# Rotary embedding: the half-swap moves from a TensorE permutation matmul to partition-shifted ScalarE copies from PSUM to PSUM

A Trainium2 kernel in raw Bass, reviewed for correctness before it was run.

## The reference

~~~python
import jax, jax.numpy as jnp
from jax import lax
import numpy as np
D_MODEL = 1024
BATCH = 1
SEQ = 256
DEPTH = 2
CHUNK = 64
HEAD_DIM = 64
N_Q_HEADS = D_MODEL // HEAD_DIM
GQA_GROUP = 8
N_KV_HEADS = N_Q_HEADS // GQA_GROUP
WINDOW = 128
WIN_CHUNKS = WINDOW // CHUNK
ROPE_THETA = 10000.0
CONV_CHANNELS = D_MODEL
CONV_WIDTH = 31
D_FF = 2816
FFN_CONV_WIDTH = 3
EPS = 1e-5
NEG_INF = -1e30
ATTN_W = N_Q_HEADS * HEAD_DIM
KV_W = N_KV_HEADS * HEAD_DIM
IN_PROJ = ATTN_W + 2 * KV_W + 2 * CONV_CHANNELS + 2 * D_MODEL
SPLITS = (ATTN_W, ATTN_W + KV_W, ATTN_W + 2 * KV_W, ATTN_W + 2 * KV_W + 2 * CONV_CHANNELS)
kernel_name = 'hybrid_swa_sink_conformer_conv_convffn'
def rmsnorm(x, g):
    xf = x.astype(jnp.float32)
    y = xf * lax.rsqrt(jnp.mean(xf * xf, axis=-1, keepdims=True) + EPS)
    return (y * g.astype(jnp.float32)).astype(x.dtype)
def layernorm(x, g, b):
    xf = x.astype(jnp.float32)
    mu = jnp.mean(xf, axis=-1, keepdims=True)
    xc = xf - mu
    y = xc * lax.rsqrt(jnp.mean(xc * xc, axis=-1, keepdims=True) + EPS)
    return (y * g.astype(jnp.float32) + b.astype(jnp.float32)).astype(x.dtype)
def rope_tables(positions):
    inv_freq = ROPE_THETA ** (-jnp.arange(0, HEAD_DIM, 2, dtype=jnp.float32) / HEAD_DIM)
    ang = positions.astype(jnp.float32)[..., None] * inv_freq
    return jnp.cos(ang), jnp.sin(ang)
def apply_rope(t, cos, sin):
    tf = t.astype(jnp.float32)
    t1, t2 = jnp.split(tf, 2, axis=-1)
    c = cos[:, :, None, :]
    s = sin[:, :, None, :]
    return jnp.concatenate([t1 * c - t2 * s, t2 * c + t1 * s], axis=-1).astype(t.dtype)
def causal_dwconv(x, w, b):
    k = w.shape[0]
    y = lax.conv_general_dilated(
        x, w[:, None, :].astype(x.dtype), window_strides=(1,), padding=[(k - 1, 0)],
        dimension_numbers=('NWC', 'WIO', 'NWC'), feature_group_count=x.shape[-1])
    return y + b
def _shift_chunks(t, o):
    if o == 0:
        return t
    pad = jnp.zeros_like(t[:, :o])
    return jnp.concatenate([pad, t[:, :-o]], axis=1)
def sliding_window_sink_attention(q, k, v, sinks):
    B, S = q.shape[0], q.shape[1]
    n_chunks = S // CHUNK
    offsets = list(range(WIN_CHUNKS - 1, -1, -1))
    qc = q.reshape(B, n_chunks, CHUNK, N_KV_HEADS, GQA_GROUP, HEAD_DIM)
    kc = k.reshape(B, n_chunks, CHUNK, N_KV_HEADS, HEAD_DIM)
    vc = v.reshape(B, n_chunks, CHUNK, N_KV_HEADS, HEAD_DIM)
    kb = jnp.concatenate([_shift_chunks(kc, o) for o in offsets], axis=2)
    vb = jnp.concatenate([_shift_chunks(vc, o) for o in offsets], axis=2)
    scale = HEAD_DIM ** -0.5
    s = jnp.einsum('bcqkgd,bcjkd->bckgqj', qc, kb).astype(jnp.float32) * scale
    key_chunk_off = jnp.repeat(jnp.array(offsets, dtype=jnp.int32), CHUNK)
    valid = (jnp.arange(n_chunks, dtype=jnp.int32)[:, None] - key_chunk_off[None, :]) >= 0
    s = jnp.where(valid[None, :, None, None, None, :], s, NEG_INF)
    sink = sinks.astype(jnp.float32).reshape(N_KV_HEADS, GQA_GROUP)[None, None, :, :, None, None]
    m = jnp.maximum(jnp.max(s, axis=-1, keepdims=True), sink)
    p = jnp.exp(s - m)
    denom = jnp.sum(p, axis=-1, keepdims=True) + jnp.exp(sink - m)
    probs = (p / denom).astype(v.dtype)
    o = jnp.einsum('bckgqj,bcjkd->bcqkgd', probs, vb)
    return o.reshape(B, S, ATTN_W)
def setup_inputs(seed: int = 0) -> dict:
    key = jax.random.key(seed)
    ks = jax.random.split(key, 20)
    f32 = jnp.float32
    def nrm(k, shape, scale):
        return jax.random.normal(k, shape, f32) * scale
    x = jax.random.normal(ks[0], (BATCH, SEQ, D_MODEL), f32)
    stream_offset = jax.random.randint(ks[1], (BATCH,), 0, 64, dtype=jnp.int32) * CHUNK
    positions = stream_offset[:, None] + jnp.arange(SEQ, dtype=jnp.int32)[None, :]
    return {
        'x': x,
        'positions': positions,
        'attn_norm_g': 1.0 + nrm(ks[2], (DEPTH, D_MODEL), 0.02),
        'w_in': nrm(ks[3], (DEPTH, D_MODEL, IN_PROJ), D_MODEL ** -0.5),
        'attn_sinks': nrm(ks[4], (DEPTH, N_Q_HEADS), 0.5),
        'w_attn_o': nrm(ks[5], (DEPTH, ATTN_W, D_MODEL), ATTN_W ** -0.5),
        'conv_dw_w': nrm(ks[6], (DEPTH, CONV_WIDTH, CONV_CHANNELS), CONV_WIDTH ** -0.5),
        'conv_dw_b': nrm(ks[7], (DEPTH, CONV_CHANNELS), 0.02),
        'conv_ln_g': 1.0 + nrm(ks[8], (DEPTH, CONV_CHANNELS), 0.02),
        'conv_ln_b': nrm(ks[9], (DEPTH, CONV_CHANNELS), 0.02),
        'w_conv_o': nrm(ks[10], (DEPTH, CONV_CHANNELS, D_MODEL), CONV_CHANNELS ** -0.5),
        'w_out': nrm(ks[11], (DEPTH, D_MODEL, D_MODEL), D_MODEL ** -0.5),
        'ffn_norm_g': 1.0 + nrm(ks[12], (DEPTH, D_MODEL), 0.02),
        'w_ffn_up': nrm(ks[13], (DEPTH, D_MODEL, 2 * D_FF), D_MODEL ** -0.5),
        'ffn_dw_w': nrm(ks[14], (DEPTH, FFN_CONV_WIDTH, 2 * D_FF), FFN_CONV_WIDTH ** -0.5),
        'ffn_dw_b': nrm(ks[15], (DEPTH, 2 * D_FF), 0.02),
        'w_ffn_down': nrm(ks[16], (DEPTH, D_FF, D_MODEL), D_FF ** -0.5),
        'final_norm_g': 1.0 + nrm(ks[17], (D_MODEL,), 0.02),
    }
def reference(x, positions, attn_norm_g, w_in, attn_sinks, w_attn_o, conv_dw_w, conv_dw_b,
              conv_ln_g, conv_ln_b, w_conv_o, w_out, ffn_norm_g, w_ffn_up, ffn_dw_w,
              ffn_dw_b, w_ffn_down, final_norm_g):
    B, S = x.shape[0], x.shape[1]
    cos, sin = rope_tables(positions)
    for l in range(DEPTH):
        h = rmsnorm(x, attn_norm_g[l])
        proj = h @ w_in[l]
        q, k, v, conv_in, gate_logits = jnp.split(proj, SPLITS, axis=-1)
        q = apply_rope(q.reshape(B, S, N_Q_HEADS, HEAD_DIM), cos, sin)
        k = apply_rope(k.reshape(B, S, N_KV_HEADS, HEAD_DIM), cos, sin)
        v = v.reshape(B, S, N_KV_HEADS, HEAD_DIM)
        y_attn = sliding_window_sink_attention(q, k, v, attn_sinks[l]) @ w_attn_o[l]
        ca, cb = jnp.split(conv_in, 2, axis=-1)
        u = ca * jax.nn.sigmoid(cb)
        u = causal_dwconv(u, conv_dw_w[l], conv_dw_b[l])
        u = jax.nn.silu(layernorm(u, conv_ln_g[l], conv_ln_b[l]))
        y_conv = u @ w_conv_o[l]
        g_attn, g_conv = jnp.split(gate_logits, 2, axis=-1)
        merged = jax.nn.sigmoid(g_attn) * y_attn + jax.nn.sigmoid(g_conv) * y_conv
        x = x + merged @ w_out[l]
        h = rmsnorm(x, ffn_norm_g[l])
        up = causal_dwconv(h @ w_ffn_up[l], ffn_dw_w[l], ffn_dw_b[l])
        gt, val = jnp.split(up, 2, axis=-1)
        x = x + (jax.nn.silu(gt) * val) @ w_ffn_down[l]
    return rmsnorm(x, final_norm_g)
_drawn_inputs = setup_inputs
def setup_inputs(seed=0):
    import zlib
    import numpy as np
    out = dict(_drawn_inputs(seed))
    spreads = {}
    factors = {'attn_norm_g': 4.548,
     'attn_sinks': 8.0,
     'conv_dw_b': 2.673,
     'conv_ln_g': 4.945,
     'conv_ln_b': 5.633,
     'ffn_norm_g': 2.891,
     'ffn_dw_b': 2.8,
     'final_norm_g': 2.871}
    for name, (base, spread) in spreads.items():
        noise = np.random.default_rng([zlib.crc32(name.encode()), seed]).standard_normal(out[name].shape)
        drawn = base * np.exp(spread * noise) if base else spread * noise
        out[name] = __import__('jax').numpy.asarray(drawn.astype(out[name].dtype))
    for name, factor in factors.items():
        out[name] = (out[name] * factor).astype(out[name].dtype)
    return out
~~~

## The kernel before

This version passed the check below.

Parts that the change does not touch are left out, as marked.

~~~python
import concourse.bass as bass
from concourse import mybir
from contextlib import ExitStack
DEPTH, D_MODEL, SEQ = 2, 1024, 256
CHUNK, HEAD_DIM, N_HEADS, N_KV = 64, 64, 16, 2
CONV_WIDTH, D_FF = 31, 2816
THETA, EPS = 10000.0, 1e-5
P = 128
NT = D_MODEL // P
T = SEQ
FT = D_FF // P
N_CHUNKS = SEQ // CHUNK
N_PAIRS = N_HEADS // 2
GROUPS = N_CHUNKS * N_KV
GROUP_PAIRS = N_PAIRS // N_KV
BLOCKS = 16
UNIT = BLOCKS * P
RING = 3
U_GLU, U_KV, U_Q, U_GATE = 0, 8, 9, 13
U_AO, U_CO, U_OUT, U_FFN = 21, 25, 29, 33
FFN_STEPS = FT // 2
UNITS = U_FFN + 3 * FFN_STEPS
AHEAD = 2
PIECES = 4
PIECE = UNIT // PIECES
POOL_PIECES = (4, 4, 2)
WARMUPS = 18
USES = UNITS // RING
PA_G, PA_CB, PA_LG, PA_LB, PA_FG = 0, 8, 16, 24, 32
PA_CW = 40
PA_SINK = PA_CW + NT * CONV_WIDTH
PA_FW = PA_SINK + N_PAIRS
NPAR = PA_FW + 2 * FT * 4
C_FREQ, C_EPS, C_HALFPI, C_GAIN, C_SWAP, C_ID = 0, 1, 2, 4, 20, 148
NCONST, NEARLY = 276, 20
TAPS = CONV_WIDTH
CONV_STEPS = TAPS * NT // 2
ROUNDING = 1.5 * 2.0 ** 23
PI_BELOW = 3.1415925
ANGLE_SCALES = (2 ** 20, 2 ** 10, 1)
TABLE_STEPS = 4 + 5 * len(ANGLE_SCALES)
def pi_parts(scale):
    import numpy as np
    rest, parts = np.float64(2 * np.pi * scale), []
    for _ in range(2):
        unit = 2.0 ** (np.floor(np.log2(rest)) - 11)
        parts.append(float(np.floor(rest / unit) * unit))
        rest = rest - parts[-1]
    return parts + [float(np.float32(rest))]
def hybrid_encoder(nc, x_in, pos_in, const_in, par_in, gf_in, w_in, y_out):
    f32, f32r, i32 = mybir.dt.float32, mybir.dt.float32r, mybir.dt.int32
    ALU, ACT, AX = mybir.AluOpType, mybir.ActivationFunctionType, mybir.AxisListType
    ctx = ExitStack()
    with ctx:
        def sb(name, shape, dt=f32):
            return ctx.enter_context(nc.sbuf_tensor(name, shape, dt))
        def pb(name):
            return ctx.enter_context(nc.psum_tensor(name, [P, 2, T], f32))
        def sem(name):
            return ctx.enter_context(nc.semaphore(name))
# ... lines 61 to 67 left out
        fh, fl = oh[:, 0:4, :], ol[:, 0:4, :]
        const = sb("const", [P, NCONST])
        ones = sb("ones", [P, P])
        par_all = sb("par_all", [P, DEPTH * NPAR])
# ... lines 72 to 74 left out
        cv = sb("cv", [P, NT, T])
        gate = sb("gate", [P, 2, NT, T])
        qk = sb("qk", [P, 4096])
        qr = qk[0:HEAD_DIM, :].rearrange("p (i c o t) -> p i c o t", i=N_PAIRS, c=N_CHUNKS, o=2)
        sq = qk[:, 0:2048].rearrange("p (n t) -> p n t", n=NT)
        h32 = qk[:, 2048:4096].rearrange("p (n t) -> p n t", n=NT)
        fbuf = qk[:, 2048:4096].rearrange("p (a n t) -> p a n t", a=2, n=4)
        kvraw = sb("kvraw", [P, 2, T])
        kr = sb("kr", [HEAD_DIM, N_KV, T])
        vwin = sb("vwin", [P, N_CHUNKS, P])
        probs = [sb(f"probs{i}", [P, GROUP_PAIRS, P]) for i in range(2)]
        probsT = [sb(f"probsT{i}", [P, GROUP_PAIRS, P]) for i in range(2)]
        top = sb("top", [P, GROUPS, GROUP_PAIRS, 2])
        less_top = sb("less_top", [P, GROUPS, GROUP_PAIRS, 2])
        mass = sb("mass", [P, GROUPS, GROUP_PAIRS, 2])
        whole, share = sb("whole", [P, GROUPS, GROUP_PAIRS]), sb("share", [P, GROUPS, GROUP_PAIRS])
        lnv, rstd = sb("lnv", [P, T]), sb("rstd", [P, T])
        qraw = [gate[:, 0, 4 + 2 * i:6 + 2 * i, :] for i in range(2)]
        rope_a = gate[:, 1, 4:6, :]
        up = gate[:, 0, 0:4, :].rearrange("p (a n) t -> p a n t", a=2)
        pos_i, turns = probs[0][:, 0:2, :].bitcast(i32), probsT[0][:, 2:4, :]
        ang, aabs = sb("ang", [P, 2, P])[:, :, :], sb("aabs", [P, 2, P])[:, :, :]
        pu = [pb(f"pu{s}") for s in range(RING)]
        ps = [pb(f"ps{i}") for i in range(2)]
        pt, po, pc = pb("pt"), pb("po"), pb("pc")
        down = [ps[0], ps[1], pt, pc]
        swish = [pt, pc]
        outputs = po[:, 0, :].rearrange("p (b t) -> p b t", b=GROUP_PAIRS)
        raw_in = [sem(f"raw_in{s}") for s in range(RING)]
        piece_in = [[sem(f"piece_in{s}_{p}") for p in range(PIECES)] for s in range(RING)]
        hi_ready = [sem(f"hi_ready{s}") for s in range(RING)]
        lo_ready = [sem(f"lo_ready{s}") for s in range(RING)]
        unit_done = [sem(f"unit_done{s}") for s in range(RING)]
        x_in_s = [sem(f"x_in{p}") for p in range(NT // 2)]
        c_in, matrices_in, pos_s, gf_in_s = sem("const_in"), sem("matrices_in"), sem("pos_in"), sem("gf_in")
        par_in_s = [sem(f"par_in{l}") for l in range(DEPTH)]
        copied, x_kept, glu_scaled, late_low = sem("copied"), sem("x_kept"), sem("glu_scaled"), sem("late_low")
        setup, table, act_table = sem("setup"), sem("table"), sem("act_table")
        par_ready, pad_zero = sem("par_ready"), sem("pad_zero")
        sq_ready, stat_done, ln_done, rstd_ready = sem("sq_ready"), sem("stat_done"), sem("ln_done"), sem("rstd_ready")
        h32_ready, hh_ready, hl_ready, x_ready = sem("h32_ready"), sem("hh_ready"), sem("hl_ready"), sem("x_ready")
        glu_tanh, u_ready, conv_step = sem("glu_tanh"), sem("u_ready"), sem("conv_step")
        kv_raw, q_raw, rot_done, rope_ab, rope_done = sem("kv_raw"), sem("q_raw"), sem("rot_done"), sem("rope_ab"), sem("rope_done")
        vt_done, v_ready = sem("vt_done"), sem("v_ready")
        s_done, mx_step, exp_done, den_step, p_ready = sem("s_done"), sem("mx_step"), sem("exp_done"), sem("den_step"), sem("p_ready")
        tr_done, pt_ready, pv_done, oh_ready, ol_ready = sem("tr_done"), sem("pt_ready"), sem("pv_done"), sem("oh_ready"), sem("ol_ready")
        xc_ready, t_ready, silu_ready, uh_ready, ul_ready = sem("xc_ready"), sem("t_ready"), sem("silu_ready"), sem("uh_ready"), sem("ul_ready")
        gate_ready, m_step = sem("gate_ready"), sem("m_step")
        down_zero, down_done, up_ready, f_conv0, f_tap, f_silu, f_ready, fh_ready, fl_ready = [
            sem(n) for n in ("down_zero", "down_done", "up_ready", "f_conv0", "f_tap", "f_silu", "f_ready", "fh_ready", "fl_ready")]
        y_ready, y_out_s = sem("y_ready"), sem("y_out")
        def uses(l, u):
            return l * USES + u // RING
        def finished(l, u):
            return uses(l, u) + 1
# ... lines 130 to 133 left out
        def result_read(l, u):
            if u < U_KV:
                return u_ready, l * NT + u + 1
            if u < U_GATE:
                return rope_ab, l * 10 + 2 * (u - U_KV) + 1
            if u < U_AO:
                return gate_ready, l * NT + u - U_GATE + 1
# ... lines 141 to 144 left out
            return x_ready, l * 8 + u - U_OUT + 1
        block = ctx.enter_context(nc.Block())
        @block.sync
        def _(sp):
            def load_unit(s, at):
                sp.dma_start(raw[s][:, :], w_in[at, :, :].rearrange("a p n -> p (a n)")).then_inc(raw_in[s], 16)
            def load_piece(s, p):
                at = slice(p * PIECE, (p + 1) * PIECE)
                sp.dma_start(raw[s][:, at], w_in[s:s + 1, :, at].rearrange("a p n -> p (a n)")).then_inc(piece_in[s][p], 16)
            for p in range(NT // 2):
# ... lines 155 to 160 left out
            for p in range(PIECES):
                load_piece(2, p)
            sp.dma_start(const[:, NEARLY:], const_in[:, NEARLY:]).then_inc(matrices_in, 16)
            for r in range(1, DEPTH * USES):
                for s in range(RING):
# ... lines 166 to 197 left out
        def _(act):
            A = nc.scalar.activation
            act.dma_start(const[:, 0:NEARLY], const_in[:, 0:NEARLY]).then_inc(c_in, 16)
            def split_high(l, s, n):
                act.wait_ge(raw_in[s], (l * USES + n) * 16)
                act.wait_ge(unit_done[s], l * USES + n)
                A(whi[s][:, :], raw[s][:, :], ACT.Copy).then_inc(hi_ready[s], 1)
            def next_high(l, u):
                if u + RING < UNITS:
                    split_high(l, (u + RING) % RING, (u + RING) // RING)
            def high_piece(s, p):
                at = slice(p * PIECE, (p + 1) * PIECE)
                act.wait_ge(piece_in[s][p], 16)
                A(whi[s][:, at], raw[s][:, at], ACT.Copy).then_inc(hi_ready[s], 1)
            def load_roots():
                act.preload_act_table_set("natural_log_exp_and_others")
            def inverse_root(bank, stats, roots, out):
                act.wait_ge(stat_done, stats)
                A(lnv[:, :], bank, ACT.Ln, bias=const[:, C_EPS:C_EPS + 1]).then_inc(ln_done, 1)
                act.wait_ge(ln_done, roots)
                A(out, lnv[:, :], ACT.Exp, scale=-0.5).then_inc(rstd_ready, 1)
            def gained_high(l, p, src):
                for t in (2 * p, 2 * p + 1):
                    gain = const[:, C_GAIN + l * NT + t:C_GAIN + l * NT + t + 1]
                    last = A(uh[:, t, :], src[:, t % 2, :], ACT.Copy, scale=gain)
                last.then_inc(uh_ready, 1)
            def high_pair(high, ready, before, p, src):
                act.wait_ge(h32_ready, before + 2 * p + 2)
                A(high[:, 2 * p:2 * p + 2, :], src, ACT.Copy).then_inc(ready, 1)
            def square(p):
                A(sq[:, 2 * p:2 * p + 2, :], x[:, 2 * p:2 * p + 2, :], ACT.Square).then_inc(sq_ready, 1)
# ... lines 229 to 248 left out
            for l in range(DEPTH):
# ... lines 250 to 254 left out
                for i in range(NT):
                    u = U_GLU + i
                    if i == 0:
                        act.wait_ge(glu_scaled, l + 1)
                    else:
                        act.wait_ge(unit_done[u % RING], finished(l, u))
                    if i >= 2:
                        act.wait_ge(u_ready, l * NT + i - 1)
                    A(kvraw[:, i % 2, :], pu[u % RING][:, 1, :], ACT.Tanh, scale=0.5).then_inc(glu_tanh, 1)
                    if i == NT - 1 and l == 0:
                        act.wait_ge(table, TABLE_STEPS)
                        A(sin[:, :], ang, ACT.Sin).then_inc(act_table, 1)
                        A(cos[:, :], aabs, ACT.Sin, scale=-1.0, bias=const[:, C_HALFPI:C_HALFPI + 1]).then_inc(act_table, 1)
                    next_high(l, u)
                u = U_KV
                act.wait_ge(unit_done[u % RING], finished(l, u))
                act.wait_ge(u_ready, l * NT + NT)
                A(kvraw[:, 0, :], pu[u % RING][:, 0, :], ACT.Copy, scale=HEAD_DIM ** -0.5)
                A(kvraw[:, 1, :], pu[u % RING][:, 1, :], ACT.Copy).then_inc(kv_raw, 1)
                next_high(l, u)
                for i in range(4):
                    u = U_Q + i
                    act.wait_ge(unit_done[u % RING], finished(l, u))
                    if i >= 2:
                        act.wait_ge(rope_done, l * 10 + 2 * i)
                    A(qraw[i % 2], pu[u % RING][:, :, :], ACT.Copy).then_inc(q_raw, 1)
                    if i == 1:
                        act.wait_ge(vt_done, l + 1)
                        A(vwin[0:CHUNK, 0, :], po[0:CHUNK, 0, 0:P], ACT.Copy).then_inc(v_ready, 1)
                        A(vwin[:, 1:N_CHUNKS, :], po[:, :, :].rearrange("p a (b t) -> p (a b) t", t=P)[:, 1:N_CHUNKS, :], ACT.Copy).then_inc(v_ready, 1)
                    next_high(l, u)
                def evict_transposed(n):
                    act.wait_ge(tr_done, l * GROUPS + n + 1)
                    A(probsT[n % 2][:, :, :], pt[:, :, :].rearrange("p a (b t) -> p (a b) t", t=P), ACT.Copy).then_inc(pt_ready, 1)
                def high_of_o(n):
                    c, g = n % N_CHUNKS, n // N_CHUNKS
                    act.wait_ge(pv_done, l * GROUPS + n + 1)
                    A(oh[:, 4 * g:4 * g + 4, CHUNK * c:CHUNK * c + CHUNK], outputs, ACT.Copy).then_inc(oh_ready, 1)
                def exps(n):
                    keys = CHUNK if n % N_CHUNKS == 0 else P
                    g = n // N_CHUNKS
                    act.wait_ge(mx_step, (l * GROUPS + n) * 3 + 3)
# ... lines 297 to 302 left out
                def probabilities(n):
                    keys = CHUNK if n % N_CHUNKS == 0 else P
                    act.wait_ge(den_step, (l * GROUPS + n) * 2 + 2)
                    for j in range(GROUP_PAIRS):
                        pr = probs[n % 2][:, j, 0:keys]
                        last = A(pr, pr, ACT.Copy, scale=share[:, n, j:j + 1])
                    last.then_inc(p_ready, 1)
                for i in range(NT):
# ... lines 311 to 317 left out
                    if i == 4:
                        act.wait_ge(rope_done, l * 10 + 10)
                    act.wait_ge(unit_done[u % RING], finished(l, u))
                    A(gate[:, :, i, :], pu[u % RING][:, :, :], ACT.Tanh, scale=0.5).then_inc(gate_ready, 1)
                    next_high(l, u)
                evict_transposed(GROUPS - 1)
# ... lines 324 to 342 left out
                for i in range(4):
                    act.wait_ge(m_step, l * 12 + 4 + 2 * i + 2)
                    A(hh[:, 2 * i:2 * i + 2, :], pu[(U_CO + i) % RING][:, :, :], ACT.Copy, scale=0.5).then_inc(hh_ready, 1)
                    next_high(l, U_CO + i)
                for i in range(4):
# ... lines 348 to 364 left out
                def hidden_high(k, ab, parity):
                    act.wait_ge(f_ready, k + 1)
                    A(fh[:, 2 * parity + ab, :], fbuf[:, ab, 3, :], ACT.Copy).then_inc(fh_ready, 1)
                base = l * FT
                hidden_tile(base, 0, PA_FW, PA_FW + FT * 4, None, lambda: next_high(l, U_FFN))
# ... lines 370 to 396 left out
                if l < DEPTH - 1:
                    for i in range(4):
                        act.wait_ge(ul_ready, (l + 1) * 12 + i + 1)
                        A(x[:, 2 * i:2 * i + 2, :], down[i][:, :, :], ACT.Copy).then_inc(x_kept, 1)
                inverse_root(po[:, 0, :], l * 4 + 5, l * 3 + 4, rstd[:, :])
        @block.vector
        def _(dve):
            V = nc.vector
            V.memset(vwin[CHUNK:P, 0, :], 0.0).then_inc(setup, 1)
            done = [0]
            def step(instruction):
                done[0] += 1
                instruction.then_inc(table, 1)
                dve.wait_ge(table, done[0])
            def angle_reduced(scale, turns):
                parts = pi_parts(scale)
                step(V.tensor_scalar(turns, ang, 1.0 / sum(parts), ROUNDING, ALU.mult, ALU.add))
# ... lines 414 to 449 left out
            for l in range(DEPTH):
# ... lines 451 to 469 left out
                def glu(i):
                    u = U_GLU + i
                    dve.wait_ge(glu_tanh, l * NT + i + 1)
                    V.scalar_tensor_tensor(upad[:, i, CONV_WIDTH - 1:], kvraw[:, i % 2, :], 1.0, pu[u % RING][:, 0, :],
                                           ALU.add, ALU.mult).then_inc(u_ready, 1)
                def conv(first, last):
                    for n in range(first, last):
                        pair, k = n // TAPS, n % TAPS
                        for j in range(2):
# ... lines 479 to 483 left out
                            if k == 0:
                                dve.wait_ge(u_ready, l * NT + t + 1)
                                V.tensor_scalar(sums, upad[:, t, 0:T], w, par[:, PA_CB + t:PA_CB + t + 1], ALU.mult, ALU.add).then_inc(conv_step, 1)
                            else:
                                out = sums if k < TAPS - 1 else cv[:, t, :]
                                V.scalar_tensor_tensor(out, upad[:, t, k:k + T], w, sums, ALU.mult, ALU.add).then_inc(conv_step, 1)
                glu(0)
# ... lines 491 to 495 left out
                    assert done[0] == TABLE_STEPS
                glu(1)
                for i in range(2, NT):
                    conv(6 * (i - 2), 6 * (i - 1))
                    glu(i)
                conv(36, 42)
                def rotate(n, src, tiles, scale, outs):
                    a, b = rope_a[:, 0:tiles, :], pt[:, 0:tiles, :]
                    c = cos[:, :].unsqueeze(1).to_broadcast([P, tiles, T])
                    s = sin[:, :].unsqueeze(1).to_broadcast([P, tiles, T])
                    if n:
                        dve.wait_ge(rope_done, l * 10 + 2 * n)
                    V.scalar_tensor_tensor(a, src, scale, c, ALU.mult, ALU.mult).then_inc(rope_ab, 1)
                    dve.wait_ge(rot_done, l * 5 + n + 1)
                    V.tensor_tensor(b, b, s, ALU.mult).then_inc(rope_ab, 1)
                    dve.wait_ge(rope_ab, l * 10 + 2 * n + 2)
                    for odd in range(2):
                        rows = slice(64 * odd, 64 * odd + 64)
                        split = [v[rows].rearrange("p n (c t) -> p n c t", c=N_CHUNKS) for v in (a, b)]
                        V.tensor_tensor(outs[odd], split[0], split[1], ALU.add).then_inc(rope_done, 1)
                dve.wait_ge(act_table, 2)
                dve.wait_ge(kv_raw, l + 1)
                rotate(0, pu[U_KV % RING][:, 0:1, :], 1, HEAD_DIM ** -0.5, [kr[:, g:g + 1, :].rearrange("p n (c t) -> p n c t", c=N_CHUNKS) for g in range(N_KV)])
                conv(42, 47)
                for i in range(4):
                    dve.wait_ge(q_raw, l * 4 + i + 1)
                    rotate(1 + i, pu[(U_Q + i) % RING][:, :, :], 2, 1.0, [qr[:, 2 * i:2 * i + 2, :, odd, :] for odd in range(2)])
                    if i < 3:
                        conv(47 + 4 * i, 51 + 4 * i)
                def maxima(n):
                    keys = CHUNK if n % N_CHUNKS == 0 else P
                    scores = ps[n % 2][:, :, :].rearrange("p a (b t) -> p (a b) t", t=P)[:, :, 0:keys]
                    first = (l * GROUPS + n) * 3
                    dve.wait_ge(s_done, l * GROUPS + n + 1)
                    V.tensor_reduce(top[:, n, :, 0], scores, AX.X, ALU.max).then_inc(mx_step, 1)
                    dve.wait_ge(mx_step, first + 1)
                    V.tensor_reduce(less_top[:, n, :, 0], top[:, n, :, :], AX.X, ALU.max, negate=True).then_inc(mx_step, 1)
                    dve.wait_ge(mx_step, first + 2)
                    V.tensor_reduce(mass[:, n, :, 0], less_top[:, n, :, :], AX.X, ALU.add).then_inc(mx_step, 1)
                def denominators(n):
                    keys = CHUNK if n % N_CHUNKS == 0 else P
                    first = (l * GROUPS + n) * 2
                    dve.wait_ge(exp_done, l * GROUPS + n + 1)
# ... lines 539 to 543 left out
                def low_of_o(n):
                    c, g = n % N_CHUNKS, n // N_CHUNKS
                    dve.wait_ge(oh_ready, l * GROUPS + n + 1)
                    at = (slice(0, P), slice(4 * g, 4 * g + 4), slice(CHUNK * c, CHUNK * c + CHUNK))
                    V.tensor_tensor(ol[at], outputs, oh[at].bitcast(f32), ALU.subtract).then_inc(ol_ready, 1)
                step_now = 59
# ... lines 550 to 560 left out
                def merge_attention(i):
# ... lines 562 to 564 left out
                    g0 = gate[:, 0, 2 * i:2 * i + 2, :]
                    V.scalar_tensor_tensor(g0, g0, 1.0, pu[u % RING][:, :, :], ALU.add, ALU.mult).then_inc(m_step, 1)
                conv(step_now, CONV_STEPS)
                merge_attention(0)
# ... lines 569 to 590 left out
                for i in range(4):
# ... lines 592 to 594 left out
                    y = pu[u % RING][:, :, :]
                    V.scalar_tensor_tensor(y, gate[:, 1, 2 * i:2 * i + 2, :], 1.0, y, ALU.add, ALU.mult).then_inc(m_step, 1)
                    dve.wait_ge(m_step, l * 12 + 4 + 2 * i + 1)
                    V.tensor_tensor(y, y, gate[:, 0, 2 * i:2 * i + 2, :], ALU.add).then_inc(m_step, 1)
                    dve.wait_ge(hh_ready, l * 8 + 4 + i + 1)
                    V.scalar_tensor_tensor(hl[:, 2 * i:2 * i + 2, :], y, 0.5, hh[:, 2 * i:2 * i + 2, :].bitcast(f32),
# ... lines 601 to 608 left out
                for i in range(4):
                    u = U_OUT + i
                    dve.wait_ge(unit_done[u % RING], finished(l, u))
                    x2 = x[:, 2 * i:2 * i + 2, :]
                    V.tensor_tensor(x2, pu[u % RING][:, :, :], x2, ALU.add).then_inc(x_ready, 1)
                    dve.wait_ge(x_ready, l * 8 + i + 1)
                    for t in (2 * i, 2 * i + 1):
# ... lines 616 to 680 left out
            for t in range(NT):
                V.scalar_tensor_tensor(h32[:, t, :], down[t // 2][:, t % 2, :], gf[:, t:t + 1], rstd[:, :], ALU.mult, ALU.mult).then_inc(y_ready, 1)
        @block.tensor
        def _(pe):
            MM = nc.tensor.matmul
            def product(out, s, block, hi, lo, start, stop, accumulate=False):
                w = slice(block * P, block * P + P)
                MM(out, whi[s][:, w], hi, start=start, stop=False, skip_group_check=accumulate)
                MM(out, whi[s][:, w], lo, start=False, stop=False, skip_group_check=accumulate)
                return MM(out, wlo[s][:, w], hi, start=False, stop=stop, skip_group_check=accumulate)
            def unit(s, uses_before, hi, lo, ready=None, between=None):
                pe.wait_ge(hi_ready[s], hi_count(uses_before))
                pe.wait_ge(lo_ready[s], lo_count(s, uses_before))
                for m in range(2):
                    if m == 1 and between is not None:
                        between()
                    for k in range(NT):
                        if ready is not None and m == 0 and k % 2 == 0:
                            ready(k // 2)
                        last = product(pu[s][:, m, :], s, 2 * k + m, hi[:, k, :], lo[:, k, :], k == 0, k == NT - 1)
                last.then_inc(unit_done[s], 1)
            def sum_pair(bank, src, p, sem, value):
                pe.wait_ge(sem, value)
                for t in (2 * p, 2 * p + 1):
                    last = MM(bank, ones[:, :], src[:, t, :], start=(t == 0), stop=(t == NT - 1), skip_group_check=True)
                if p == NT // 2 - 1:
                    last.then_inc(stat_done, 1)
                return last
            pe.wait_ge(setup, 2)
            def paired_unit(s, hi, lo, before, sums):
                for p in range(NT // 2):
                    before(p)
                    for k in (2 * p, 2 * p + 1):
                        for m in range(2):
                            last = product(pu[s][:, m, :], s, 2 * k + m, hi[:, k, :], lo[:, k, :], k == 0 and m == 0, k == NT - 1, True)
                    if p == NT // 2 - 1:
                        last.then_inc(unit_done[s], 1)
                    for q in sums[p]:
                        sum_pair(po[:, 0, :], sq, q, sq_ready, sums[4] + q + 1)
            for _ in range(WARMUPS):
                MM(pu[1][:, 0, 0:P], ones[:, :], ones[:, :], start=True, stop=True)
            swap, ident = const[:, C_SWAP:C_SWAP + P], const[:, C_ID:C_ID + P]
            for l in range(DEPTH):
                def standard(u, hi, lo, ready=None, between=None):
                    if u >= RING:
                        pe.wait_ge(*result_read(l, u - RING))
                    unit(u % RING, uses(l, u), hi, lo, ready, between)
                def parts_ready(high, high_before, low, low_before):
                    def ready(p):
                        pe.wait_ge(high, high_before + p + 1)
                        pe.wait_ge(low, low_before + p + 1)
                    return ready
                def swap_halves(n, src, tiles):
                    if n:
                        pe.wait_ge(rope_done, l * 10 + 2 * n)
                    MM(pt[:, 0:tiles, :], swap, src, start=True, stop=True).then_inc(rot_done, 1)
                def scores(n):
                    c, g = n % N_CHUNKS, n // N_CHUNKS
                    keys = slice(max(c - 1, 0) * CHUNK, (c + 1) * CHUNK)
                    pe.wait_ge(rope_done, l * 10 + (6 if g == 0 else 10))
                    if n >= 2:
                        pe.wait_ge(exp_done, l * GROUPS + n - 1)
                    bank = ps[n % 2][:, :, :].rearrange("p a (b t) -> p (a b) t", t=P)
                    for j in range(GROUP_PAIRS):
                        last = MM(bank[:, j, 0:keys.stop - keys.start], qr[:, GROUP_PAIRS * g + j, c, :, :],
                                  kr[:, g, keys], start=True, stop=True)
                    last.then_inc(s_done, 1)
                def transpose_probs(n):
                    pe.wait_ge(p_ready, l * GROUPS + n + 1)
                    pe.wait_ge(rope_done, l * 10 + 10)
                    if n:
                        pe.wait_ge(pt_ready, l * GROUPS + n)
                    bank = pt[:, :, :].rearrange("p a (b t) -> p (a b) t", t=P)
                    for j in range(GROUP_PAIRS):
                        last = nc.tensor.transpose(bank[:, j, :], probs[n % 2][:, j, :], ident)
                    last.then_inc(tr_done, 1)
                def values(n):
# ... lines 758 to 762 left out
                    for odd in range(2):
                        rows, queries = slice(64 * odd, 64 * odd + 64), slice(CHUNK * odd, CHUNK * odd + CHUNK)
                        last = MM(outputs[rows, :, :], vwin[:, c, HEAD_DIM * g:HEAD_DIM * g + HEAD_DIM],
                                  probsT[n % 2][:, :, queries], start=True, stop=True)
                    last.then_inc(pv_done, 1)
                def mean_pair(p):
# ... lines 769 to 789 left out
                def piece_ready(s, p):
                    pe.wait_ge(hi_ready[s], p + 1)
                    if p < POOL_PIECES[s]:
                        pe.wait_ge(lo_ready[s], p + 1)
                    else:
                        pe.wait_ge(late_low, p + 1 - POOL_PIECES[s])
                paired_unit(U_GLU, uh, ul, first_parts, ((0,), (1, 2, 3), (), (), 0) if l == 0 else ((2,), (3,), (), (), l * 12))
                paired_unit(U_GLU + 1, hh, hl, second_parts, ((), (), (), (), 0))
                for i in range(2, NT):
                    if l == 0 and i == 2:
                        pe.wait_ge(table, 7)
                        paired_unit(U_GLU + i, hh, hl, lambda p: piece_ready(U_GLU + 2, p), ((), (), (), (), 0))
                    else:
                        standard(U_GLU + i, hh, hl)
                if l == 0:
                    pe.wait_ge(matrices_in, 16)
                standard(U_KV, hh, hl)
                standard(U_Q, hh, hl)
                pe.wait_ge(kv_raw, l + 1)
                swap_halves(0, kvraw[:, 0:1, :], 1)
                windows = po[:, :, :].rearrange("p a (b t) -> p (a b) t", t=P)
                for c in range(1, N_CHUNKS):
                    nc.tensor.transpose(windows[:, c, :], kvraw[:, 1, CHUNK * (c - 1):CHUNK * (c + 1)], ident)
                nc.tensor.transpose(windows[0:CHUNK, 0, :], kvraw[:, 1, 0:CHUNK], ident).then_inc(vt_done, 1)
                for i in range(4):
                    if i < 3:
                        standard(U_Q + 1 + i, hh, hl)
                    else:
                        scores(0)
                        standard(U_GATE, hh, hl)
                    pe.wait_ge(q_raw, l * 4 + i + 1)
                    swap_halves(1 + i, qraw[i % 2], 2)
                scores(1)
                def group_half(i, group):
                    s, n = (U_AO + i) % RING, uses(l, U_AO + i)
                    if group == 0:
                        pe.wait_ge(*result_read(l, U_AO + i - RING))
                        pe.wait_ge(hi_ready[s], hi_count(n))
                        pe.wait_ge(lo_ready[s], lo_count(s, n))
                        pe.wait_ge(oh_ready, l * GROUPS + N_CHUNKS)
                        pe.wait_ge(ol_ready, l * GROUPS + N_CHUNKS)
                    else:
                        pe.wait_ge(oh_ready, l * GROUPS + GROUPS)
                        pe.wait_ge(ol_ready, l * GROUPS + GROUPS)
                    for m in range(2):
                        for k in range(GROUP_PAIRS * group, GROUP_PAIRS * (group + 1)):
                            last = product(pu[s][:, m, :], s, 2 * k + m, oh[:, k, :], ol[:, k, :],
                                           k == 0 and m == 0, k == NT - 1, True)
                    if group == 1:
                        last.then_inc(unit_done[s], 1)
                for i in range(GROUPS):
                    if i + 1 < GROUPS:
                        standard(U_GATE + i + 1, hh, hl)
                    else:
                        group_half(0, 0)
                    transpose_probs(i)
# ... lines 846 to 861 left out
                for i in range(4):
                    standard(U_CO + i, uh, ul, u_parts if i == 0 else None)
                merged = parts_ready(hh_ready, l * 8 + 4, hl_ready, l * 8 + 4)
                for i in range(4):
# ... lines 866 to 910 left out
def kernel(**inputs):
    import numpy as np
    import concourse.bacc as bacc
    from concourse.bass_utils import run_bass_kernel_spmd
    a = {n: np.ascontiguousarray(v) for n, v in inputs.items()}
    def columns(v):
        v = v.reshape(v.shape[:-1] + (v.shape[-1] // P, P))
        return np.moveaxis(v, -1, 0)
    layers = []
    units = np.zeros((DEPTH * UNITS, P, UNIT), np.float32)
    for l in range(DEPTH):
        p = np.empty((P, NPAR), np.float32)
        for at, name in ((PA_G, "attn_norm_g"), (PA_CB, "conv_dw_b"), (PA_LG, "conv_ln_g"), (PA_LB, "conv_ln_b"), (PA_FG, "ffn_norm_g")):
            p[:, at:at + NT] = columns(a[name][l])
        p[:, PA_CW:PA_SINK] = columns(a["conv_dw_w"][l]).transpose(0, 2, 1).reshape(P, -1)
        p[:, PA_SINK:PA_FW] = np.repeat(a["attn_sinks"][l].reshape(N_PAIRS, 2).T, HEAD_DIM, axis=0)
        taps = columns(np.concatenate([a["ffn_dw_w"][l], a["ffn_dw_b"][l][None]]))
        p[:, PA_FW:] = taps.transpose(0, 2, 1).reshape(P, -1)
        layers.append(p)
        w_in = a["w_in"][l].reshape(NT, P, -1, P)
        kv, q, glu, gates = 8, 0, 10, 26
        order = [(w_in, glu + i, glu + NT + i) for i in range(NT)] + [(w_in, kv, kv + 1)]
        order += [(w_in, q + 2 * i, q + 2 * i + 1) for i in range(4)]
        order += [(w_in, gates + i, gates + NT + i) for i in range(NT)]
        for name in ("w_attn_o", "w_conv_o", "w_out"):
            w = a[name][l].reshape(NT, P, -1, P)
            order += [(w, 2 * i, 2 * i + 1) for i in range(4)]
        up = a["w_ffn_up"][l].reshape(NT, P, -1, P)
        ups = [(up, i, FT + i) for i in range(FT)]
        down = a["w_ffn_down"][l].reshape(FFN_STEPS, 2, P, D_MODEL)
        order += ups[0:2]
        for j in range(1, FFN_STEPS):
            order += [ups[2 * j], ups[2 * j + 1], down[j - 1]]
        order += [down[FFN_STEPS - 1]]
        for n, item in enumerate(order):
            if isinstance(item, tuple):
                w, c0, c1 = item
                block = w[:, :, [c0, c1], :].transpose(1, 0, 2, 3)
            else:
                block = item.transpose(1, 0, 2)
            units[l * UNITS + n] = block.reshape(P, UNIT)
    const = np.zeros((P, NCONST), np.float32)
    d = np.arange(P)
    const[:, C_FREQ] = THETA ** (-(d % 32) / 32.0)
    const[d ^ 32, C_SWAP + d] = np.where(d % 64 < 32, -1.0, 1.0)
    const[d, C_ID + d] = 1.0
    const[:, C_EPS], const[:, C_HALFPI] = EPS, np.pi / 2
    const[:, C_GAIN:C_SWAP] = columns(a["attn_norm_g"]).reshape(P, -1)
    arrays = {
        "x_t": np.ascontiguousarray(columns(a["x"][0]).transpose(0, 2, 1)),
        "positions": a["positions"].reshape(1, SEQ) if a["positions"].dtype == np.int32 else a["positions"],
        "const": const,
        "params": np.ascontiguousarray(np.concatenate(layers, axis=1)),
        "final_g": np.ascontiguousarray(columns(a["final_norm_g"])),
        "weights": units,
    }
    nc = bacc.Bacc("TRN2", target_bir_lowering=False, num_devices=1)
    args = [nc.dram_tensor("in_" + n, v.shape, mybir.dt.from_np(v.dtype), kind="ExternalInput").ap() for n, v in arrays.items()]
    out = nc.dram_tensor("out_y", (P, NT, SEQ), mybir.dt.float32, kind="ExternalOutput").ap()
    hybrid_encoder(nc, *args, out)
    r = run_bass_kernel_spmd(nc, [{"in_" + n: v for n, v in arrays.items()}], core_ids=[0])
    y = r.results[0]["out_y"]
    return np.ascontiguousarray(y.transpose(2, 1, 0)).reshape(1, SEQ, D_MODEL)
~~~

## The change

The rotary step needs each head's two 32-row halves exchanged, with the first negated. This version drops the swap matrix and the SBUF copies of raw q and k. ScalarE instead reads the projection result in PSUM and writes the swapped, signed and scaled halves straight into `pt`, one 32-partition block at a time. TensorE loses five fp32 matmuls per layer, the constant block shrinks by 128 columns, and the `q_raw` handshake goes away.

~~~diff
--- before.py
+++ after.py
@@ -30,10 +30,10 @@
 PA_CW = 40
 PA_SINK = PA_CW + NT * CONV_WIDTH
 PA_FW = PA_SINK + N_PAIRS
 NPAR = PA_FW + 2 * FT * 4
-C_FREQ, C_EPS, C_HALFPI, C_GAIN, C_SWAP, C_ID = 0, 1, 2, 4, 20, 148
-NCONST, NEARLY = 276, 20
+C_FREQ, C_EPS, C_HALFPI, C_GAIN, C_ID = 0, 1, 2, 4, 20
+NCONST, NEARLY = 148, 20
 TAPS = CONV_WIDTH
 CONV_STEPS = TAPS * NT // 2
 ROUNDING = 1.5 * 2.0 ** 23
 PI_BELOW = 3.1415925
@@ -88,9 +88,8 @@
         less_top = sb("less_top", [P, GROUPS, GROUP_PAIRS, 2])
         mass = sb("mass", [P, GROUPS, GROUP_PAIRS, 2])
         whole, share = sb("whole", [P, GROUPS, GROUP_PAIRS]), sb("share", [P, GROUPS, GROUP_PAIRS])
         lnv, rstd = sb("lnv", [P, T]), sb("rstd", [P, T])
-        qraw = [gate[:, 0, 4 + 2 * i:6 + 2 * i, :] for i in range(2)]
         rope_a = gate[:, 1, 4:6, :]
         up = gate[:, 0, 0:4, :].rearrange("p (a n) t -> p a n t", a=2)
         pos_i, turns = probs[0][:, 0:2, :].bitcast(i32), probsT[0][:, 2:4, :]
         ang, aabs = sb("ang", [P, 2, P])[:, :, :], sb("aabs", [P, 2, P])[:, :, :]
@@ -113,9 +112,9 @@
         par_ready, pad_zero = sem("par_ready"), sem("pad_zero")
         sq_ready, stat_done, ln_done, rstd_ready = sem("sq_ready"), sem("stat_done"), sem("ln_done"), sem("rstd_ready")
         h32_ready, hh_ready, hl_ready, x_ready = sem("h32_ready"), sem("hh_ready"), sem("hl_ready"), sem("x_ready")
         glu_tanh, u_ready, conv_step = sem("glu_tanh"), sem("u_ready"), sem("conv_step")
-        kv_raw, q_raw, rot_done, rope_ab, rope_done = sem("kv_raw"), sem("q_raw"), sem("rot_done"), sem("rope_ab"), sem("rope_done")
+        kv_raw, rot_done, rope_ab, rope_done = sem("kv_raw"), sem("rot_done"), sem("rope_ab"), sem("rope_done")
         vt_done, v_ready = sem("vt_done"), sem("v_ready")
         s_done, mx_step, exp_done, den_step, p_ready = sem("s_done"), sem("mx_step"), sem("exp_done"), sem("den_step"), sem("p_ready")
         tr_done, pt_ready, pv_done, oh_ready, ol_ready = sem("tr_done"), sem("pt_ready"), sem("pv_done"), sem("oh_ready"), sem("ol_ready")
         xc_ready, t_ready, silu_ready, uh_ready, ul_ready = sem("xc_ready"), sem("t_ready"), sem("silu_ready"), sem("uh_ready"), sem("ul_ready")
@@ -265,20 +264,25 @@
                         act.wait_ge(table, TABLE_STEPS)
                         A(sin[:, :], ang, ACT.Sin).then_inc(act_table, 1)
                         A(cos[:, :], aabs, ACT.Sin, scale=-1.0, bias=const[:, C_HALFPI:C_HALFPI + 1]).then_inc(act_table, 1)
                     next_high(l, u)
+                def swap_halves(n, src, tiles, scale):
+                    if n:
+                        act.wait_ge(rope_ab, l * 10 + 2 * n)
+                    for block in range(4):
+                        rows, other = slice(32 * block, 32 * block + 32), slice(32 * (block ^ 1), 32 * (block ^ 1) + 32)
+                        last = A(pt[rows, 0:tiles, :], src[other], ACT.Copy, scale=scale if block % 2 else -scale)
+                    last.then_inc(rot_done, 1)
                 u = U_KV
                 act.wait_ge(unit_done[u % RING], finished(l, u))
                 act.wait_ge(u_ready, l * NT + NT)
-                A(kvraw[:, 0, :], pu[u % RING][:, 0, :], ACT.Copy, scale=HEAD_DIM ** -0.5)
+                swap_halves(0, pu[u % RING][:, 0:1, :], 1, HEAD_DIM ** -0.5)
                 A(kvraw[:, 1, :], pu[u % RING][:, 1, :], ACT.Copy).then_inc(kv_raw, 1)
                 next_high(l, u)
                 for i in range(4):
                     u = U_Q + i
                     act.wait_ge(unit_done[u % RING], finished(l, u))
-                    if i >= 2:
-                        act.wait_ge(rope_done, l * 10 + 2 * i)
-                    A(qraw[i % 2], pu[u % RING][:, :, :], ACT.Copy).then_inc(q_raw, 1)
+                    swap_halves(1 + i, pu[u % RING][:, :, :], 2, 1.0)
                     if i == 1:
                         act.wait_ge(vt_done, l + 1)
                         A(vwin[0:CHUNK, 0, :], po[0:CHUNK, 0, 0:P], ACT.Copy).then_inc(v_ready, 1)
                         A(vwin[:, 1:N_CHUNKS, :], po[:, :, :].rearrange("p a (b t) -> p (a b) t", t=P)[:, 1:N_CHUNKS, :], ACT.Copy).then_inc(v_ready, 1)
@@ -504,10 +508,10 @@
                     c = cos[:, :].unsqueeze(1).to_broadcast([P, tiles, T])
                     s = sin[:, :].unsqueeze(1).to_broadcast([P, tiles, T])
                     if n:
                         dve.wait_ge(rope_done, l * 10 + 2 * n)
+                    dve.wait_ge(rot_done, l * 5 + n + 1)
                     V.scalar_tensor_tensor(a, src, scale, c, ALU.mult, ALU.mult).then_inc(rope_ab, 1)
-                    dve.wait_ge(rot_done, l * 5 + n + 1)
                     V.tensor_tensor(b, b, s, ALU.mult).then_inc(rope_ab, 1)
                     dve.wait_ge(rope_ab, l * 10 + 2 * n + 2)
                     for odd in range(2):
                         rows = slice(64 * odd, 64 * odd + 64)
@@ -517,9 +521,8 @@
                 dve.wait_ge(kv_raw, l + 1)
                 rotate(0, pu[U_KV % RING][:, 0:1, :], 1, HEAD_DIM ** -0.5, [kr[:, g:g + 1, :].rearrange("p n (c t) -> p n c t", c=N_CHUNKS) for g in range(N_KV)])
                 conv(42, 47)
                 for i in range(4):
-                    dve.wait_ge(q_raw, l * 4 + i + 1)
                     rotate(1 + i, pu[(U_Q + i) % RING][:, :, :], 2, 1.0, [qr[:, 2 * i:2 * i + 2, :, odd, :] for odd in range(2)])
                     if i < 3:
                         conv(47 + 4 * i, 51 + 4 * i)
                 def maxima(n):
@@ -718,9 +721,9 @@
                     for q in sums[p]:
                         sum_pair(po[:, 0, :], sq, q, sq_ready, sums[4] + q + 1)
             for _ in range(WARMUPS):
                 MM(pu[1][:, 0, 0:P], ones[:, :], ones[:, :], start=True, stop=True)
-            swap, ident = const[:, C_SWAP:C_SWAP + P], const[:, C_ID:C_ID + P]
+            ident = const[:, C_ID:C_ID + P]
             for l in range(DEPTH):
                 def standard(u, hi, lo, ready=None, between=None):
                     if u >= RING:
                         pe.wait_ge(*result_read(l, u - RING))
@@ -729,12 +732,8 @@
                     def ready(p):
                         pe.wait_ge(high, high_before + p + 1)
                         pe.wait_ge(low, low_before + p + 1)
                     return ready
-                def swap_halves(n, src, tiles):
-                    if n:
-                        pe.wait_ge(rope_done, l * 10 + 2 * n)
-                    MM(pt[:, 0:tiles, :], swap, src, start=True, stop=True).then_inc(rot_done, 1)
                 def scores(n):
                     c, g = n % N_CHUNKS, n // N_CHUNKS
                     keys = slice(max(c - 1, 0) * CHUNK, (c + 1) * CHUNK)
                     pe.wait_ge(rope_done, l * 10 + (6 if g == 0 else 10))
@@ -805,9 +804,8 @@
                     pe.wait_ge(matrices_in, 16)
                 standard(U_KV, hh, hl)
                 standard(U_Q, hh, hl)
                 pe.wait_ge(kv_raw, l + 1)
-                swap_halves(0, kvraw[:, 0:1, :], 1)
                 windows = po[:, :, :].rearrange("p a (b t) -> p (a b) t", t=P)
                 for c in range(1, N_CHUNKS):
                     nc.tensor.transpose(windows[:, c, :], kvraw[:, 1, CHUNK * (c - 1):CHUNK * (c + 1)], ident)
                 nc.tensor.transpose(windows[0:CHUNK, 0, :], kvraw[:, 1, 0:CHUNK], ident).then_inc(vt_done, 1)
@@ -816,10 +814,8 @@
                         standard(U_Q + 1 + i, hh, hl)
                     else:
                         scores(0)
                         standard(U_GATE, hh, hl)
-                    pe.wait_ge(q_raw, l * 4 + i + 1)
-                    swap_halves(1 + i, qraw[i % 2], 2)
                 scores(1)
                 def group_half(i, group):
                     s, n = (U_AO + i) % RING, uses(l, U_AO + i)
                     if group == 0:
@@ -951,12 +947,11 @@
             units[l * UNITS + n] = block.reshape(P, UNIT)
     const = np.zeros((P, NCONST), np.float32)
     d = np.arange(P)
     const[:, C_FREQ] = THETA ** (-(d % 32) / 32.0)
-    const[d ^ 32, C_SWAP + d] = np.where(d % 64 < 32, -1.0, 1.0)
     const[d, C_ID + d] = 1.0
     const[:, C_EPS], const[:, C_HALFPI] = EPS, np.pi / 2
-    const[:, C_GAIN:C_SWAP] = columns(a["attn_norm_g"]).reshape(P, -1)
+    const[:, C_GAIN:C_ID] = columns(a["attn_norm_g"]).reshape(P, -1)
     arrays = {
         "x_t": np.ascontiguousarray(columns(a["x"][0]).transpose(0, 2, 1)),
         "positions": a["positions"].reshape(1, SEQ) if a["positions"].dtype == np.int32 else a["positions"],
         "const": const,
~~~

## The check

The check is the build for the chip, then a run in the instruction-level simulator with its race detector on. The run must end, and the outputs must be finite and agree with the reference within bounds. The ways it can end:

A. it passes
B. a data race: two accesses to the same memory (SBUF, PSUM or DRAM) that nothing orders, a PSUM bank conflict among them
C. a semaphore race: a wait that different increments can meet, or an increment or clear that is not ordered with a wait and can change what the wait sees
D. deadlock or hang: instructions wait on each other for ever, whether the build finds the cycle, the simulator stops, or the run times out
E. NaN or inf turns up in an output or on the way
F. wrong values: finite, but they differ from the reference by more than the check allows
G. a read of memory that was never written or still holds another tile's data, or an access out of bounds
H. the build refuses the kernel: no space, an operand or instruction that the hardware rules do not allow, or a check of the builder such as low-precision accumulation
I. the chip stops the program with an error

## The review, before the run

**Bank `pt`, reused from one rotation to the next (least trust).** The writer of `pt` is now ScalarE in `swap_halves`. The reader is VectorE in `rotate`, where `b = pt[:, 0:tiles, :]`.

VectorE touches `b` in two stages. First comes the in-place `V.tensor_tensor(b, b, s, ALU.mult).then_inc(rope_ab, 1)`. Then come two adds, `V.tensor_tensor(outs[odd], split[0], split[1], ALU.add).then_inc(rope_done, 1)`, where `split[1]` is a view of `b`. The last read of `pt` is therefore signalled by `rope_done`.

The removed TensorE helper waited for `rope_done, l * 10 + 2 * n`. The new one waits for `act.wait_ge(rope_ab, l * 10 + 2 * n)`. The numeric value is the same, but the event is different.

- Rotation 0 raises `rope_ab` to 1 with the cosine product and to 2 with the sine product.
- Its adds raise `rope_done` to 1 and 2 afterwards.
- For n = 1 in layer 0, ScalarE is released at `rope_ab` = 2. That is the value VectorE itself waits for before it starts the adds.
- ScalarE's writes to `pt[0:32]` onward and VectorE's adds from `pt` therefore start from the same event, with nothing between them.

Other chains that could close the gap:
- `unit_done` for U_Q and U_Q+1 depends on `u_ready` of earlier GLU units, not on the adds.
- U_Q+2 depends on `rope_ab` 1, and U_Q+3 on `rope_ab` 3. The latter proves that rotation 0's adds ended, but n = 4 needs those of rotation 3.
- `vt_done` at i == 1 follows `kv_raw`, not the adds.
- VectorE's own `rope_done` wait at the top of `rotate` does not hold ScalarE back.

So n = 1 to 4 are unordered in both layers. The overlap is also likely in time. VectorE has conv steps 36 to 41 (twelve instructions) before rotation 0, so ScalarE is probably already parked on `rope_ab`. `pt` is [P, 2, 256] fp32, which is one 2 KiB bank. The PSUM page of the Trainium skill counts a ScalarE write against a VectorE read in one bank and quadrant as a collision.

**Bank `pu`.** ScalarE reads it in `swap_halves`, then VectorE reads it for the cosine product. The moved `dve.wait_ge(rot_done, l * 5 + n + 1)` orders the two. For k, the second ScalarE read (the v half) is covered by `kv_raw`. TensorE's reuse waits on `rope_ab` 2n+1, which now follows both readers. Safe.

**`pt` before and after the rotary phase.** In layer 1, ScalarE waits for `u_ready` at `l * NT + NT` before swap 0, so swap 0 looks ordered after the visible users. `transpose_probs` waits for `rope_done` at 10, after every add. Safe as far as shown.

**Counts.** `rot_done` gets five increments per layer, against waits of `l * 5 + n + 1`. `rope_ab` and `rope_done` each get ten. The `q_raw` declaration, increments and waits are removed together.

**Deadlock.** ScalarE swap n needs rotation n−1's sine product. Rotation n needs swap n. `scores(0)` needs `rope_done` 6, which needs swap 2 and unit U_Q+1. There is no cycle.

**Numerics.** The old matrix gave −src[d^32] where d % 64 < 32. Blocks 0 and 2 now use `-scale` and blocks 1 and 3 use `scale`. The k scale of 1/8 is applied to both products. The values match when ordered.

**Build.** The blocks start at partitions 0, 32, 64 and 96 with 32 rows each, and input and output shapes match. The output is fp32 in PSUM. VectorE already shifts partitions in `outs[odd]`, so a shifted output is probably accepted on ScalarE too.

**Constants.** `C_ID` = 20 and `NCONST` = 148. The gain slice 4:20 holds 16 columns for two layers of eight tiles, and `const[:, NEARLY:]` loads exactly the identity. `kvraw[:, 0, :]` and `qraw` have no remaining reader in the q/k path.

Chances: A 4%, B 88%, C 1%, D 1%, E 1%, F 2%, G 1%, H 2%, I 0%.

Forecast: B

## The result

The version failed with a data race.

~~~text
PsumBankConflict: PSUM bank conflict (core 0): Activation WRITE(pt) and the earlier DVE READ(pt) both use PSUM bank 5, partitions 0-31, and nothing orders them: the earlier instruction is DVE instruction #147 and engine Activation is only synchronized with DVE instructions through #146. Two engines may not access one 2048-byte PSUM bank within the same 32-partition quadrant at the same time, reads included and whether or not their bytes overlap (here partitions 0-63 on DVE and 0-31 on Activation): the bank is one single-ported RAM per partition and the hardware does not arbitrate. On trn2 the NEFF runs to completion and NRT reports TRAINIUM_NC_ERROR_TYPE_PSUM_COLLISION (NRT_EXEC_COMPLETED_WITH_ERR, code 1004), a colliding read can return corrupted data and a colliding Activation or DVE write is mostly dropped; measured for every pairing of a PE write, an Activation read or write and a DVE read or write in one block, clean across quadrants and across banks. Order the two with a semaphore wait, or put them on different banks. (neuron-cc's scheduler fences such pairs, in a pass concourse does not run; Tile serializes the accesses to each PSUM bank.)
Prior Instruction I-2184 : DVE TensorTensor wait:S[rope_ab]>=2 out=[dt.float32@kr_set:[[512, 64], [1, 256]]] in=[dt.float32@gate_set+3072:[[4096, 64], [1, 256]], dt.float32@pt_set:[[512, 64], [1, 256]]] op=AluOpType.add  update:S[rope_done]++1
Current Instruction I-649 : ACT Activation wait:S[rope_ab]>=2 out=[dt.float32@pt_set:[[512, 32], [1, 512]]] in=[dt.float32@pu0_set+16384:[[512, 32], [1, 512]], 0, -1, 0] func=ActivationFunctionType.Copy 
~~~

## The repair

A later version passed the same check. Against the failing version:

~~~diff
--- before.py
+++ after.py
@@ -261,19 +261,19 @@
                         act.wait_ge(u_ready, l * NT + i - 1)
                     A(kvraw[:, i % 2, :], pu[u % RING][:, 1, :], ACT.Tanh, scale=0.5).then_inc(glu_tanh, 1)
                     if i == NT - 1 and l == 0:
                         act.wait_ge(table, TABLE_STEPS)
                         A(sin[:, :], ang, ACT.Sin).then_inc(act_table, 1)
                         A(cos[:, :], aabs, ACT.Sin, scale=-1.0, bias=const[:, C_HALFPI:C_HALFPI + 1]).then_inc(act_table, 1)
                     next_high(l, u)
                 def swap_halves(n, src, tiles, scale):
                     if n:
-                        act.wait_ge(rope_ab, l * 10 + 2 * n)
+                        act.wait_ge(rope_done, l * 10 + 2 * n)
                     for block in range(4):
                         rows, other = slice(32 * block, 32 * block + 32), slice(32 * (block ^ 1), 32 * (block ^ 1) + 32)
                         last = A(pt[rows, 0:tiles, :], src[other], ACT.Copy, scale=scale if block % 2 else -scale)
                     last.then_inc(rot_done, 1)
                 u = U_KV
                 act.wait_ge(unit_done[u % RING], finished(l, u))
                 act.wait_ge(u_ready, l * NT + NT)
                 swap_halves(0, pu[u % RING][:, 0:1, :], 1, HEAD_DIM ** -0.5)
                 A(kvraw[:, 1, :], pu[u % RING][:, 1, :], ACT.Copy).then_inc(kv_raw, 1)
~~~

## Why

**The fault.** `pt` holds the swapped halves for one rotation at a time. In this version ScalarE fills it in `swap_halves`. VectorE then reads it twice in `rotate`: in the in-place sine product, and again in the two adds. The adds read it through `split[1]`, a view of `b`.

The sine product signals `rope_ab`. The adds, which are the last readers, signal `rope_done`. The new helper waits on the first of these:

`act.wait_ge(rope_ab, l * 10 + 2 * n)`

That wait proves that the previous rotation's sine product has ended, but not that its adds have. The removed TensorE helper used the same number on the other semaphore: `pe.wait_ge(rope_done, l * 10 + 2 * n)`.

**The count, layer 0.** Rotation 0 treats k. Its cosine product takes `rope_ab` to 1 and its sine product takes it to 2. VectorE then passes `dve.wait_ge(rope_ab, l * 10 + 2 * n + 2)`, which is 2, and issues the add for `odd` = 0 and then the add for `odd` = 1.

For n = 1, `swap_halves` waits for `rope_ab` at 0 * 10 + 2 * 1 = 2. The same increment releases the adds of rotation 0 and the ScalarE copies that overwrite their input.

**How the tool's message follows.**
- The prior instruction is a TensorTensor add into `kr_set` over 64 partitions, with `wait:S[rope_ab]>=2` and `update:S[rope_done]++1`. It is the `odd` = 0 add of rotation 0.
- The current instruction also has `wait:S[rope_ab]>=2`. It writes 32 partitions of `pt_set`, 512 columns each, and reads `pu0_set+16384`.
- `U_Q` is 9 and 9 % 3 is 0, so `pu0` is the first q unit. Offset 16384 is 32 rows of 512, so the source is partitions 32 to 63. This is block 0 of the n = 1 swap.
- The tool says ScalarE is synchronized through DVE instruction #146 and not #147. That fits #146 being the sine product, whose increment ScalarE waited for.

The bytes overlap too: the add reads columns 0 to 255 of rows 0 to 63, and the copy writes columns 0 to 511 of rows 0 to 31. So this is a write-after-read hazard on the same data as well as a shared bank.

By the code, the swaps for n = 2, 3 and 4 have the same gap, and so do those for n = 1 to 4 in layer 1. The message names only the pair for n = 1 in layer 0, so no run printed here confirms the others.

**The repair.** One line changes: `act.wait_ge(rope_done, l * 10 + 2 * n)`. Each rotation raises `rope_done` by two, so the value 2n within a layer arrives only when both adds of rotation n−1 have finished. Each add waited for the sine product, so the new wait covers that reader and writer of `pt` too.

This cures the hazard, because ScalarE can no longer write `pt` before its last reader is done. It adds no cycle as far as the printed code shows: what rotation n−1 waits for from ScalarE (swap n−1, and for rotation 0 also `act_table` and `kv_raw`) comes earlier in ScalarE's program than swap n. The repaired version passed the same check.

The other edits play no part in the fault and stay in the repair. Among them are the dropped swap matrix, the new `C_ID` and `NCONST`, the removal of `q_raw`, and the `rot_done` wait moved above the cosine product. That moved wait orders the two engines' reads of `pu`, which is a different bank.

**Not settled.** The message shows missing order. It does not show whether the two instructions overlapped in simulated time, or whether any output value came out wrong.

## On a chip

Yes, it could do harm: the PSUM page of the Trainium skill says that two engines on one bank and quadrant at once raise an error, with the run ending in status 1004, and that colliding reads mostly return wrong data. By the code alone, a ScalarE copy that lands before the add has read its rows would also put q's swapped half into the rotated k. Whether the timing on a chip makes them overlap is not shown.

## The review in hindsight

The forecast was right in letter and in place. The deciding step was to find the last read of `pt` and the semaphore it raises: "The last read of `pt` is therefore signalled by `rope_done`." The review set that against the `rope_ab` wait and counted rotation 0 to `rope_ab` = 2, which is the pair the tool reported.

It also tested whether another chain could close the gap (`unit_done`, `vt_done`, VectorE's own `rope_done` wait) before it called the accesses unordered.

The remark that ScalarE is "probably already parked on `rope_ab`" is a guess about timing that no run shows. The conclusion did not need it, because the checker objects to missing order.

The review named the writes to `pt[0:32]` and the adds from `pt`, and cited the bank collision, but did not say outright that the copy overwrites the very bytes the add reads. That would have made the case stronger.

## What to carry to other kernels

When the producer of a reused buffer moves to another engine, list every earlier reader and writer of the buffer and check that the new producer's waits cover each of them. Here the semaphore raised by the last reader covered the rest, because the adds had themselves waited for the sine product; readers on different engines may each need a wait. An in-place update need not be the last reader. Two semaphores with the same count formula are not interchangeable: check which instruction makes each increment. If producer and consumer wait for the same value of the same semaphore, that wait does not order them against each other. In PSUM, do this per bank and 32-partition quadrant, reads included.
